# A change to a kernel

A Trainium2 kernel in raw Bass. Each change is traced through the code before it is run; then its result is given, and at the end why.

## The inputs

From the reference program:

~~~python
D_MODEL = 1024
BATCH = 1
SEQ = 256
DEPTH = 2
HEAD_DIM = 64
ROPE_DIM = HEAD_DIM // 4
ROPE_THETA = 500000.0
NORM_EPS = 1e-6
Q_BLOCK = 128
SCALE = HEAD_DIM ** -0.5
NEG = -1e30
FORCE = 1e9
NSA_HEADS = 5
CMP_BLOCK = 32
CMP_STRIDE = 16
CMP_HIDDEN = 128
SLC_BLOCK = 64
SLC_TOPN = 16
WIN = 512
DSA_HEADS = 5
IDX_HEADS = 8
IDX_DIM = 32
IDX_ROPE_DIM = IDX_DIM // 4
DSA_TOPK_MAX = 256
DIL_PAIRS = ((128, 1), (512, 4), (2048, 16))
DIL_HEADS_PER_GROUP = 2
DIL_HEADS = len(DIL_PAIRS) * DIL_HEADS_PER_GROUP
DIL_KEYS = DIL_PAIRS[0][0] // DIL_PAIRS[0][1] + 1
D_MIX = (NSA_HEADS + DSA_HEADS + DIL_HEADS) * HEAD_DIM
D_FF = 2816
CONV_WIDTH = 3
IN_SPLITS = (
    NSA_HEADS * HEAD_DIM,
    HEAD_DIM, HEAD_DIM,
    HEAD_DIM, HEAD_DIM,
    HEAD_DIM, HEAD_DIM,
    3 * NSA_HEADS,
    DSA_HEADS * HEAD_DIM, HEAD_DIM, HEAD_DIM,
    IDX_HEADS * IDX_DIM, IDX_DIM, IDX_HEADS,
    DIL_HEADS * HEAD_DIM, DIL_HEADS * HEAD_DIM, DIL_HEADS * HEAD_DIM,
)
DEPTH_2 = 1
def setup_inputs(seed=0):
    out = dict(first_inputs(seed))
    for name, value in second_inputs(seed + 1).items():
        if name != "x":
            out[name + "_2"] = value
    return out
def setup_inputs(seed=0):
    import zlib
    import numpy as np
    out = dict(_drawn_inputs(seed))
    spreads = {}
    factors = {'cmp_pos': 4.847,
     'conv_b': 3.905,
     'lru_b_a_2': 64.0,
     'lru_b_x_2': 52.181,
     'hgrn_norm_2': 3.982,
     'lru_conv_b_2': 4.097}
    for name, (base, spread) in spreads.items():
        noise = np.random.default_rng([zlib.crc32(name.encode()), seed]).standard_normal(out[name].shape)
        drawn = base * np.exp(spread * noise) if base else spread * noise
        out[name] = jnp.asarray(drawn.astype(out[name].dtype))
    for name, factor in factors.items():
        out[name] = (out[name] * factor).astype(out[name].dtype)
    return out
~~~

## The kernel

This version passes the check below. Parts that the changes do not touch are left out, as marked.

~~~python
from contextlib import ExitStack
from itertools import zip_longest
import numpy as np
import concourse.bass as bass
from concourse import mybir
F32 = mybir.dt.float32
F32R = mybir.dt.float32r
BF16 = mybir.dt.bfloat16
ALU = mybir.AluOpType
ACT = mybir.ActivationFunctionType
AX = mybir.AxisListType
D = 1024
L = 256
# ... lines 14 to 29 left out
def second_layout():
    at, n = {}, 0
    for name, w in (("lp", 8), ("lcw", 8), ("lcb", 2), ("psc", 2),
# ... lines 33 to 56 left out
def stream_plan():
    plan = []
    for l in range(2):
# ... lines 60 to 65 left out
        for j in range(11):
            plan += [("f", l, "up", j, 0, CH), ("f", l, "up", 11 + j, 0, CH)]
# ... lines 68 to 80 left out
    for j in range(16):
        plan.append(("f", 2, "up", j, 0, CH))
# ... lines 83 to 104 left out
    def wait_ge(self, sem, value):
        if self.seen.get(sem.name, 0) < value:
            self.e.wait_ge(sem, value)
            self.seen[sem.name] = value
# ... lines 109 to 113 left out
def program(nc, wst, prm, msk, prm2, gains, lvl, xt, x, out):
    ctx = ExitStack()
    with ctx:
# ... lines 117 to 121 left out
        tile_at = {entry[1:5]: m for m, entry in enumerate(plan)}
# ... lines 123 to 180 left out
        norm_of = {n: nscr[i % 2] for i, n in enumerate(
            [("n1", 0), ("n2", 0), ("n1", 1), ("n2", 1), "final", ("mp", 2), "post1", ("lp", 2), "post2"])}
# ... lines 183 to 252 left out
        (hi, squares, diag, hh_done, proj0, qk_a, gate_exp, relu, tanh_h, exped, pt_a, last_v, ce_turned, mix_hh, act,
         ff_low, ff_cc, ff_tanh, gh_done, gated, normed_a) = act_all = signals(
            SQ, "hi squares diag hh_done proj0 qk_a gate_exp relu tanh_h exped pt_a last_v ce_turned mix_hh act "
# ... lines 256 to 363 left out
        TURNB = {"n1": ((2, 3), (4, 5)), "n2": ((2, 3), (6, 7)), "mp": ((2, 3), (0, 1)), "lp": ((2, 3), (4, 5))}
# ... lines 365 to 368 left out
        def stream_ready(n, t, h):
# ... lines 370 to 372 left out
            if name == "lp":
# ... lines 374 to 392 left out
        def tensor_program(e):
# ... lines 394 to 425 left out
            def tokens_half(m, t, bank, k0, first, last, ready, high_first=None, between=None,
# ... lines 427 to 432 left out
                for k in ks:
                    high, low = source(k0 + k)
# ... lines 435 to 438 left out
                    e.matmul(o, high[:, s], wh[:, k, :], start=first and k == 0, stop=False)
                    mm = e.matmul(o, high[:, s], wl[:, k, :], start=False, stop=False)
# ... lines 441 to 452 left out
                    for t in range(2):
                        s, o = slice(128 * t, 128 * t + 128), PB[banks[t]][:, :]
                        bank_free(banks[t])
                        for k in (2 * pair, 2 * pair + 1):
                            q.wait_ge(*(hi[m] if k == 3 else hi["quarter", k]))
                            q.wait_ge(*ready[k])
                            e.matmul(o, hh[:, k, s], wh[:, k, :], start=k == 0, stop=False)
                            e.matmul(o, hl[:, k, s], wh[:, k, :], start=False, stop=False)
                for t in range(2):
                    s, o = slice(128 * t, 128 * t + 128), PB[banks[t]][:, :]
                    for k in range(4):
                        q.wait_ge(*(lo_v[m] if k == 3 else lo_v["quarter", k]))
                        mm = e.matmul(o, hh[:, k, s], wl[:, k, :], start=False, stop=False)
                    mm.then_inc(*(used(m) if t else half_used(m)))
            def weights_high_first(m, bank, k0, pieces, ready):
                wh, wl = (w.rearrange("p (k c) -> p k c", k=4) for w in parts(m))
                o = PB[bank][:, :]
                for k in range(4):
                    q.wait_ge(*pieces[k // 2])
                    q.wait_ge(*ready[k0 + k])
                    e.matmul(o, hh[:, k0 + k, 0:128], wh[:, k, :], start=False, stop=False)
                    e.matmul(o, hl[:, k0 + k, 0:128], wh[:, k, :], start=False, stop=False)
                q.wait_ge(*lo_of(m)[m])
                for k in range(4):
                    mm = e.matmul(o, hh[:, k0 + k, 0:128], wl[:, k, :], start=False, stop=k == 3)
                mm.then_inc(*half_used(m))
            def by_tokens(m, banks, k0, first, last, ready, **source):
                for t in range(2):
                    tokens_half(m, t, banks[t], k0, first, last, ready, **source)
            def features(m, bank, j, k0, k1, ready):
                wh, wl = (w.rearrange("p (k c) -> p k c", k=8) for w in parts(m))
                if k0 == 0 and j == 0:
                    weights_ready(m)
                    bank_free(bank)
                o = PB[bank][:, j * L:j * L + L]
                s = slice(j * 128, j * 128 + 128)
                for k in range(k0, k1):
                    q.wait_ge(*ready[k])
                    e.matmul(o, wh[:, k, s], hh[:, k, :], start=k == 0, stop=False)
                    e.matmul(o, wh[:, k, s], hl[:, k, :], start=False, stop=False)
                    mm = e.matmul(o, wl[:, k, s], hh[:, k, :], start=False, stop=k == 7)
                if k1 == 8:
                    mm.then_inc(*(used(m) if j else half_used(m)))
            def features_high_first(m, bank, ready, high):
                wh, wl = (w.rearrange("p (k c) -> p k c", k=8) for w in parts(m))
                weights_ready(m)
                bank_free(bank)
                o = PB[bank][:, 0:L]
                for k in range(8):
                    q.wait_ge(*high[k // 2])
                    e.matmul(o, wh[:, k, 0:128], hh[:, k, :], start=k == 0, stop=False)
                    e.matmul(o, wl[:, k, 0:128], hh[:, k, :], start=False, stop=False)
                for k in range(8):
                    q.wait_ge(*ready[k])
                    mm = e.matmul(o, wh[:, k, 0:128], hl[:, k, :], start=False, stop=k == 7)
                mm.then_inc(*half_used(m))
            def by_features(m, bank, ready):
                for j in range(2):
                    features(m, bank, j, 0, 8, ready)
            def wide_features(m, bank, j, k0, k1, ready):
                wh, wl = (w.rearrange("p (k c) -> p k c", k=8) for w in parts(m))
                if k0 == 0:
                    if j == 0:
                        weights_ready(m)
                    bank_free(bank)
                s = slice(j * 128, j * 128 + 128)
                both, high = PB[bank][:, :], PB[bank][:, 0:L]
                for k in range(k0, min(k1, 7)):
                    q.wait_ge(*ready[k])
                    e.matmul(both, wh[:, k, s], hb2[:, k, :, :].rearrange("p i q -> p (i q)"), start=k == 0, stop=False)
                    e.matmul(high, wl[:, k, s], hh[:, k, :], start=False, stop=False)
                if k1 == 8:
                    q.wait_ge(*ready[7])
                    e.matmul(high, wl[:, 7, s], hh[:, 7, :], start=False, stop=False)
                    mm = e.matmul(both, wh[:, 7, s], hb2[:, 7, :, :].rearrange("p i q -> p (i q)"), start=False, stop=True)
                    mm.then_inc(*(used(m) if j else half_used(m)))
            def wide_by_k(m, banks, ready, high):
                behind = 2
                wh, wl = (w.rearrange("p (k c) -> p k c", k=8) for w in parts(m))
                blocks = [(slice(j * 128, j * 128 + 128), PB[banks[j]]) for j in range(2)]
                weights_ready(m)
                for i in range(8 + behind):
                    if i < 8:
                        q.wait_ge(*high[i // 2])
                        for s, b in blocks:
                            e.matmul(b[:, 0:L], wl[:, i, s], hh[:, i, :], start=False, stop=False)
                    k = i - behind
                    if k >= 0:
                        q.wait_ge(*ready[k])
                        for j, (s, b) in enumerate(blocks):
                            mm = e.matmul(b[:, :], wh[:, k, s], hb2[:, k, :, :].rearrange("p i q -> p (i q)"), start=False,
                                          stop=k == 7)
                            if k == 7:
                                mm.then_inc(*(used(m) if j else half_used(m)))
            def wide(m, banks, ready):
                wh, wl = (w.rearrange("p (k c) -> p k c", k=8) for w in parts(m))
                blocks = [(slice(j * 128, j * 128 + 128), PB[banks[j]]) for j in range(2)]
                q.wait_ge(*hi[m])
                for (s, b), bank in zip(blocks, banks):
                    bank_free(bank)
                    for k in range(7):
                        q.wait_ge(*ready[k])
                        e.matmul(b[:, :], wh[:, k, s], hb2[:, k, :, :].rearrange("p i q -> p (i q)"), start=k == 0, stop=False)
                q.wait_ge(*ready[7])
                q.wait_ge(*lo_of(m)[m])
                for s, b in blocks:
                    for k in range(8):
                        e.matmul(b[:, 0:L], wl[:, k, s], hh[:, k, :], start=False, stop=False)
                for j, (s, b) in enumerate(blocks):
                    mm = e.matmul(b[:, :], wh[:, 7, s], hb2[:, 7, :, :].rearrange("p i q -> p (i q)"), start=False, stop=True)
                    mm.then_inc(*(used(m) if j else half_used(m)))
            def down(m, j, last):
                wh, wl = (w.rearrange("p (k c) -> p k c", k=2) for w in parts(m))
                weights_ready(m)
                q.wait_ge(*gl_done[m])
                if j == 0:
                    for b in range(4, 8):
                        bank_free(b)
                for t in range(2):
                    s = slice(128 * t, 128 * t + 128)
                    for k in range(2):
                        ah, al = gh[:, j % 2, k, s], gl[:, j % 2, k, s]
                        for n in range(2):
                            o = PB[DOWNB[t, n]][:, :]
                            c = slice(512 * n, 512 * n + 512)
                            e.matmul(o, ah, wh[:, k, c], start=j == 0 and k == 0, stop=False)
                            e.matmul(o, ah, wl[:, k, c], start=False, stop=False)
                            mm = e.matmul(o, al, wh[:, k, c], start=False, stop=last and k == 1)
                    mm.then_inc(*(used(m) if t else half_used(m)))
            def down_quarter(l, t, n):
                j = LAST_DOWN[l]
                m = tile_at[l, "down", j, 0]
                wh, wl = (w.rearrange("p (k c) -> p k c", k=2) for w in parts(m))
                weights_ready(m)
                q.wait_ge(*gl_done[m])
                s, c, o = slice(128 * t, 128 * t + 128), slice(512 * n, 512 * n + 512), PB[DOWNB[t, n]][:, :]
                for k in range(2):
                    e.matmul(o, gh[:, j % 2, k, s], wh[:, k, c], start=False, stop=False)
                    e.matmul(o, gh[:, j % 2, k, s], wl[:, k, c], start=False, stop=False)
                    mm = e.matmul(o, gl[:, j % 2, k, s], wh[:, k, c], start=False, stop=k == 1)
                mm.then_inc(*(used(m) if t and n else half_used(m, t, n)))
                if l < 2:
                    free[DOWNB[t, n]] = x_new[("down", l), t, n]
            def spread_scales(n, bank):
                l = n[1]
                q.wait_ge(*ones_set[min(l, 1)])
                bank_free(bank)
                for t in range(2):
                    q.wait_ge(*diag[n, t])
                    mm = e.matmul(PB[bank][:, 128 * t:128 * t + 128], ones, PT[:, 0, 128 * t:128 * t + 128], start=True, stop=True)
                mm.then_inc(*spread(l))
                free[bank] = dve[l, "spread"]
            def layer(l):
                n1 = [hl_done[("n1", l), k] for k in range(8)]
                if l == 0:
                    keep_warm(5, 3)
                def project(b, k, banks):
                    by_tokens(tile_at[l, "in", b, k], banks, 4 * k, k == 0, k == 1, n1)
                    if k:
                        free[banks[0]], free[banks[1]] = proj(l, b, 0), proj(l, b, 1)
                def evicted(b):
                    q.wait_ge(*proj(l, b, 0))
                    q.wait_ge(*proj(l, b, 1))
                def transposed(first, last):
                    q.wait_ge(s_ident, 16)
                    for n in range(first, last + 1):
                        b = PAIRB[n]
# ... lines 620 to 653 left out
                if l:
                    tokens_half(first, 0, 0, 0, True, False, n1, [hh_done[("n1", l), b] for b in range(4)])
# ... lines 656 to 682 left out
                a0, u0 = tile_at[l, "up", 0, 0], tile_at[l, "up", 11, 0]
# ... lines 684 to 693 left out
                for j in range(11):
                    if j:
                        wide(tile_at[l, "up", j, 0], (0, 1), n2)
                        wide(tile_at[l, "up", 11 + j, 0], (2, 3), n2)
# ... lines 698 to 912 left out
            def second_block():
                n = ("mp", 2)
                raw_high, raw_low = [hh_done[n, b] for b in range(4)], [hl_done[n, k] for k in range(8)]
                high, mp = [hh_done["in", b] for b in range(4)], [hl_done["in", k] for k in range(8)]
# ... lines 917 to 927 left out
                features_high_first(first, 6, mp, high)
# ... lines 929 to 1003 left out
                    bank_free(6 + i)
                    for f in range(2):
                        mm = e.matmul(PB[6 + i][:, 256 * f:256 * f + 256], wm[:, f, :], xc[:, f, :], start=True, stop=True)
                    mm.then_inc(*mm_small(name))
                    free[6 + i] = act[name]
                proj(7, 3, dve["conv out"])
                proj(8, 0, act["conv in"])
                proj(9, 1, dve["conv prod"])
                def pool_mixed():
                    pw = par2("pw").rearrange("p (f c) -> p f c", f=2)
                    q.wait_ge(*dve["pool diff"])
                    bank_free(6)
                    for f in range(2):
                        mm = e.matmul(PB[6][:, 256 * f:256 * f + 256], pw[:, f, :], s2[:, f, :], start=True, stop=True)
                    mm.then_inc(*mm_small("pool"))
                    free[6] = act["pool out"]
                def gate(n, qq):
                    half, c = divmod(qq, 2)
                    banks = [gate_bank(n, half, t) for t in range(2)]
                    by_tokens(tile_at[2, "gate", BRANCHES[n], qq], banks, 4 * c, c == 0, c == 1, mp)
                    if c:
                        for t in range(2):
                            free[banks[t]] = gated[n, half, t]
                def branch(n, half):
                    m = branch_tile(n, half)
                    c = 0 if n else 1024 * half
                    wh, wl = (w[:, c:c + 1024].rearrange("p (k c) -> p k c", k=2) for w in parts(m))
                    weights_ready(m)
                    q.wait_ge(*gl_done["y", n])
                    for t in range(2):
                        b, s = branch_bank(n, half, t), slice(128 * t, 128 * t + 128)
                        bank_free(b)
                        for kk in range(2):
                            e.matmul(PB[b][:, :], gh[:, n % 2, kk, s], wh[:, kk, :], start=kk == 0, stop=False)
                            e.matmul(PB[b][:, :], gh[:, n % 2, kk, s], wl[:, kk, :], start=False, stop=False)
                            mm = e.matmul(PB[b][:, :], gl[:, n % 2, kk, s], wh[:, kk, :], start=False, stop=kk == 1)
                        signal, key = branch_summed(n, half, t)
                        mm.then_inc(*signal(*key))
                        free[b] = b_used[n, half, t]
                def merged_turned(half):
                    for t in range(2):
                        q.wait_ge(*b_used[3, half, t, "sum"])
                        for i in range(4):
                            b, c = MERGEB[half][i // 2], 512 * half + 128 * i
                            if t == 0 and i % 2 == 0:
                                bank_free(b)
                            mm = e.transpose(PB[b][:, i % 2 * L + 128 * t:i % 2 * L + 128 * t + 128], MT[:, t, c:c + 128], ident)
                            if t and i % 2:
                                mm.then_inc(*mm_small("merged", 2 * half + i // 2))
                                free[b] = b_used["merged", 2 * half + i // 2]
                for n in range(4):
                    for half in range(2):
                        for qq in gates_of(n == 0, half):
                            gate(n, qq)
                            if n == 0 and qq == 0:
                                pool_mixed()
                            if deep:
                                step = deep.pop(0)
                                if step:
                                    step()
                            if n == 3 and qq == 2:
                                merged_turned(0)
                        branch(n, half)
                merged = [b_used["merged", k // 2] for k in range(8)]
                for k in range(2):
                    for n in range(2):
                        by_tokens(tile_at[2, "out", n, k], (4 + n, 6 + n), 4 * k, k == 0, k == 1, merged,
                                  source=lambda f: tuple(v[:, f % 2, :] for v in merged_at(f // 2)))
                        if k == n == 0:
                            merged_turned(1)
                for (t, n), b in DOWNB.items():
                    free[b] = b_used["post1", t, n]
                lp = [hl_done[("lp", 2), k] for k in range(8)]
                turn_half(("lp", 2), 0, 0)
                turn_half(("lp", 2), 1, 0)
                cleared(0, 1)
                turn_half(("lp", 2), 0, 1)
                turn_half(("lp", 2), 1, 1)
                for j in range(16):
                    b = 2 * (j % 2)
# ... lines 1084 to 1090 stand in the diff
                for t in range(2):
                    for n in range(2):
                        down_quarter(2, t, n)
            layer(0)
            layer(1)
            second_block()
        def scalar_program(e):
            q = SQ
            def split(m):
                if m is None:
                    return
                w = plan[m][5]
                q.wait_ge(*landed(m))
                if slot_before(m) is not None:
                    q.wait_ge(*used[slot_before(m)])
                e.activation(whi[:, split_slot(m), 0:w], raw[:, m % RAW, 0:w], ACT.Copy).then_inc(*hi(m))
            def ahead(*tile):
                split(two_on(*tile))
            def square(n, t, h):
                q.wait_ge(*stream_ready(n, t, h))
                e.activation(squared(n, t, h), X[:, t, 512 * h:512 * h + 512], ACT.Square, scale=1.0 / 32,
                             accum_out=norm_of[n][:, 2 * t + h:2 * t + h + 1]).then_inc(*squares(n, t, h))
            def square_half(n, h):
                for t in range(2):
                    square(n, t, h)
            def high_half(n, h, gain):
                q.wait_ge(s_prm, 16)
                for b in (2 * h, 2 * h + 1):
                    q.wait_ge(*turned[n, b])
                    for i in range(2):
# ... lines 1121 to 1127 stand in the diff
                    q.wait_ge(*powed[n, t])
                    e.activation(PT[:, 0, 128 * t:128 * t + 128], ident, ACT.Copy,
                                 scale=norm_of[n][:, 6 + t:7 + t]).then_inc(*diag(n, t))
            def layer(l):
                def project(b, t, bank):
                    c0, w = BLOCKS[b]
                    q.wait_ge(*(used if t else half_used)[tile_at[l, "in", b, 1]])
                    q.wait_ge(*powed[("n1", l), t])
                    e.activation(P[:, t, c0:c0 + w], PB[bank][:, 0:w], ACT.Copy,
                                 scale=norm_of["n1", l][:, 6 + t:7 + t]).then_inc(*proj0(l, b, t))
                def transposed(n):
                    b = PAIRB[n]
                    q.wait_ge(*mm_qk[l, n])
                    for i, (c, w, scale, copies) in enumerate(turn_pairs[n]):
                        for slot, r0, r1, rows in copies:
                            a = e.activation(QT[r1:r1 + rows, slot, :], PB[b][r0:r0 + rows, i * L:i * L + L], ACT.Copy,
                                             scale=scale)
                    a.then_inc(*qk_a(l, n))
                def indexer(t):
                    n = 128 * (t + 1)
                    q.wait_ge(*mm_idx[l, t])
                    for h in range(4):
                        if h >= 2:
                            q.wait_ge(*scored[l, t, h - 2])
                        elif t == 0:
                            q.wait_ge(*scored[l, 1, h + 2])
                        e.activation(rl[:, h % 2, 0:2 * n], PB[4 + h][:, 0:2 * n], ACT.Relu,
                                     scale=0.0625).then_inc(*relu(l, t, h))
                def high_laid(h):
                    q.wait_ge(s_first, 16)
                    q.wait_ge(s_xt[h], 16)
                    for b in (2 * h, 2 * h + 1):
                        for k in (2 * b, 2 * b + 1):
                            a = e.activation(hh[:, k, :], scaled[:, k, :], ACT.Copy, scale=par("n10")[:, k:k + 1])
                        a.then_inc(*hh_done(("n1", 0), b))
                def split_halves(m):
                    for c in range(0, CH, 1024):
                        q.wait_ge(*(landed(m) if c or m > 1 else (s_half[m], 16)))
                        e.activation(whi[:, m, c:c + 1024], raw[:, m, c:c + 1024],
                                     ACT.Copy).then_inc(*(hi(m) if c else hi("half", m)))
                if l == 0:
                    high_laid(0)
                    for k in range(4):
                        s = slice(512 * k, 512 * k + 512)
                        q.wait_ge(*(landed(0) if k >= 2 else (s_half[0], 16)))
                        e.activation(whi[:, 0, s], raw[:, 0, s], ACT.Copy).then_inc(*(hi(0) if k == 3 else hi("quarter", k)))
                    high_laid(1)
                    split_halves(1)
                    split_halves(2)
                    q.wait_ge(*hl_done[("n1", 0), 7])
                    for t, h in ((0, 0), (0, 1), (1, 0)):
                        square(("n1", 0), t, h)
                    project(0, 0, 0)
                    ahead(l, "in", 0, 1)
                else:
                    ahead(0, "down", 10, 0)
                    square_half(("n1", 1), 0)
                    high_half(("n1", 1), 0, par("n11"))
                    square_half(("n1", 1), 1)
                    high_half(("n1", 1), 1, par("n11"))
                    ahead(l, "in", 0, 0)
                    ahead(l, "in", 0, 1)
                    project(0, 0, 0)
                for t in range(2):
                    q.wait_ge(*proj(l, 0, t))
                e.activation(gs, P[:, :, C_G:C_G + 15], ACT.Exp, scale=-1.0).then_inc(*gate_exp(l))
                ahead(l, "in", 1, 0)
                transposed(1)
                transposed(3)
                ahead(l, "in", 1, 1)
                project(1, 0, 2)
                indexer(1)
                ahead(l, "in", 4, 0)
                transposed(5)
                indexer(0)
                ahead(l, "in", 4, 1)
                project(4, 0, 0)
                transposed(7)
                attention(l, transposed, project)
                ahead(l, "out", 0, 1)
# ... lines 1208 to 1219 left out
                for j in range(11):
                    ahead(l, "up", j, 0)
                    for i in range(2):
                        q.wait_ge(*(used if i else half_used)[tile_at[l, "up", j, 0]])
# ... lines 1224 to 1226 left out
                    ahead(l, "up", 11 + j, 0)
# ... lines 1228 to 1236 left out
                    for i in range(2):
                        q.wait_ge(*(used if i else half_used)[tile_at[l, "up", 11 + j, 0]])
# ... lines 1239 to 1362 left out
            def second_block():
# ... lines 1364 to 1372 left out
                for b in range(4):
                    q.wait_ge(*dve["scaled", b])
                    q.wait_ge(*used[tile_at[2, "tok", 0, b // 2]])
                    e.activation(hh[:, 2 * b:2 * b + 2, :], scaled[:, 2 * b:2 * b + 2, :], ACT.Copy).then_inc(*hh_done("in", b))
# ... lines 1377 to 1486 left out
                def merged_high(half):
                    for b in (2 * half, 2 * half + 1):
                        q.wait_ge(*mm_small["merged", b])
                        e.activation(merged_at(b)[0], halves(MERGEB[half][b % 2]), ACT.Copy,
                                     scale=0.5).then_inc(*hh_done("merged", b))
# ... lines 1492 to 1497 left out
                                going = next(deep, "end") != "end"
                            if n == 0 and qq == 0:
                                q.wait_ge(*mm_small["pool"])
                                q.wait_ge(*dve["pool diff"])
                                for f in range(2):
                                    a = e.activation(s4[:, f, :], PB[6][:, 256 * f:256 * f + 256], ACT.Copy,
                                                     scale=psc[:, f:f + 1])
                                a.then_inc(*act("pool out"))
                                q.wait_ge(*q.prev)
                                keep_y(1, s4)
                            if n == 3 and qq == 3:
                                merged_high(0)
                            for t in range(2) if qq % 2 else ():
                                q.wait_ge(*(used if t else half_used)[tile_at[2, "gate", k, qq]])
                                if n >= 2:
                                    q.wait_ge(*(b_used[0, qq // 2, t] if n == 2 else b_used[1, qq // 2, t, "sum"]))
                                e.activation(GT[:, n % 2, t, 512 * (qq // 2):512 * (qq // 2) + 512],
                                             PB[gate_bank(n, qq // 2, t)][:, :], ACT.Tanh,
                                             scale=0.5).then_inc(*gated(n, qq // 2, t))
                            if (n, qq) == (1, 3):
                                going = next(deep, "end") != "end"
                        if n or half:
                            ahead(2, "branch", k, half if n else 0)
                        if n == 1 and half:
                            q.wait_ge(*dve["lru out"])
                            keep_y(2, th[:, :, :])
                ahead(2, "out", 0, 0)
                merged_high(1)
                ahead(2, "out", 1, 0)
                ahead(2, "out", 0, 1)
                summed_by = lambda t, n: (used if t else half_used)[tile_at[2, "out", n, 1]]
                post_square("post1", 0, 0, summed_by)
                post_square("post1", 1, 0, summed_by)
                ahead(2, "out", 1, 1)
                post_square("post1", 0, 1, summed_by)
                post_square("post1", 1, 1, summed_by)
                n = ("lp", 2)
                high_half(n, 0, par2("lp"))
                high_half(n, 1, par2("lp"))
                for j in range(16):
                    ahead(2, "up", j, 0)
                    if j == 0:
                        square_half(n, 0)
                        square_half(n, 1)
                    z = (cc, th)[j % 2][:, :, :]
                    q.wait_ge(*ff_glu[2, j])
                    if j >= 2:
                        q.wait_ge(*used[tile_at[2, "down", j - 2, 0]])
                    e.activation(gh[:, j % 2, :, :], z, ACT.Copy).then_inc(*gh_done(tile_at[2, "down", j, 0]))
                    if j:
                        ahead(2, "down", j - 1, 0)
                ahead(2, "down", 15, 0)
                for t in range(2):
                    for c in range(2):
                        post_square("post2", t, c, lambda t, n: last_down(2, t, n))
            q.wait_ge(*dve["half"])
            e.activation(nscr[1], half, ACT.Copy).then_inc(*act("first"))
            layer(0)
            layer(1)
            second_block()
        def vector_program(e):
            q = VQ
            def split(m):
                if m is None or on_pool(m):
                    return
                w = plan[m][5]
                q.wait_ge(*hi[m])
                if slot_before(m) is not None:
                    q.wait_ge(*used[slot_before(m)])
                e.tensor_tensor(wlo[:, split_slot(m), 0:w], raw[:, m % RAW, 0:w], whi[:, split_slot(m), 0:w].bitcast(F32),
                                ALU.subtract).then_inc(*lo_v(m))
            def ahead(*tile):
                split(two_on(*tile))
            def mean(n, t):
                z = norm_of[n]
                e.scalar_tensor_tensor(z[:, 4 + t:5 + t], z[:, 2 * t:2 * t + 1], 1e-6, z[:, 2 * t + 1:2 * t + 2], ALU.add,
                                       ALU.add).then_inc(*mean_sq(n, t))
            def means(n):
                for t in range(2):
                    for h in range(2):
# ... lines 1578 to 1586 stand in the diff
                low_part(n, 2 * h, gain)
                low_part(n, 2 * h + 1, gain)
            def summed(l, j, i, dst):
                if l < 2:
                    q.wait_ge(*ff_low[l, j, i])
                    e.tensor_tensor(dst, PB[i][:, 0:L], dst, ALU.add).then_inc(*ff_sum(l, j, i))
                    return
                q.wait_ge(*(used if i else half_used)[tile_at[l, "up", j, 0]])
                e.tensor_reduce(dst, PB[2 * (j % 2) + i][:, :].rearrange("p (h q) -> p q h", h=2), AX.X,
                                ALU.add).then_inc(*ff_sum(l, j, i))
            def add_out(l, t, n):
                m, xs = tile_at[l, "out", n, 1], X[:, t, 512 * n:512 * n + 512]
                q.wait_ge(*(used if t else half_used)[m])
                e.tensor_tensor(xs, xs, PB[OUTB[t, n]][:, :], ALU.add).then_inc(*x_new(("out", l), t, n))
            def add_down(l, t, n):
                xs = X[:, t, 512 * n:512 * n + 512]
                q.wait_ge(*last_down(l, t, n))
                q.wait_ge(*powed[("n2", l), t])
                e.scalar_tensor_tensor(xs, PB[DOWNB[t, n]][:, :], norm_of["n2", l][:, 6 + t:7 + t], xs, ALU.mult,
                                       ALU.add).then_inc(*x_new(("down", l), t, n))
            def decay():
                lam = par("lam")
                ab, z, z2, p, sp = lam6
                q.wait_ge(*act["lam"])
                e.tensor_scalar(z2, z, 2.0, None, ALU.add).then_inc(*dve())
                q.wait_ge(*q.prev)
                e.reciprocal(z2, z2).then_inc(*dve())
                q.wait_ge(*q.prev)
                e.tensor_tensor(z, z, z2, ALU.mult).then_inc(*dve())
                q.wait_ge(*q.prev)
                e.tensor_tensor(z2, z, z, ALU.mult).then_inc(*dve())
                q.wait_ge(*q.prev)
                e.tensor_scalar(p, z2, 1.0 / 19, 1.0 / 17, ALU.mult, ALU.add).then_inc(*dve())
                for n in (15, 13, 11, 9, 7, 5, 3, 1):
                    q.wait_ge(*q.prev)
                    e.tensor_tensor(p, p, z2, ALU.mult).then_inc(*dve())
                    q.wait_ge(*q.prev)
                    e.tensor_scalar(p, p, 1.0 / n, None, ALU.add).then_inc(*dve())
                q.wait_ge(*q.prev)
                e.scalar_tensor_tensor(p, p, 2.0, z, ALU.mult, ALU.mult).then_inc(*dve())
                q.wait_ge(*q.prev)
                e.tensor_scalar(ab, lam, -1.0, 0.0, ALU.mult, ALU.max).then_inc(*dve())
                q.wait_ge(*q.prev)
                e.tensor_tensor(sp, ab, p, ALU.add).then_inc(*dve())
                q.wait_ge(*q.prev)
                e.tensor_scalar(sp, sp, -4.0, None, ALU.mult)
                e.tensor_scalar(hb[:, 0:2], par("lba"), 0.5, None, ALU.mult)
                e.tensor_scalar(hb[:, 2:4], par("lbx"), 0.5, None, ALU.mult).then_inc(*dve("half biases"))
            def layer(l):
                def project(b, bank):
                    c0, w = BLOCKS[b]
                    q.wait_ge(*used[tile_at[l, "in", b, 1]])
                    q.wait_ge(*powed[("n1", l), 1])
                    e.tensor_scalar(P[:, 1, c0:c0 + w], PB[bank][:, 0:w], norm_of["n1", l][:, 7:8], None,
                                    ALU.mult).then_inc(*proj1(l, b))
                def transposed(n):
                    b = PAIRB[n]
                    q.wait_ge(*mm_qk[l, n])
                    for i, (c, w, scale, copies) in enumerate(turn_pairs[n]):
                        for slot, r0, r1, rows in copies:
                            v = e.tensor_scalar(QT[r1:r1 + rows, slot, :], PB[b][r0:r0 + rows, i * L:i * L + L], scale, None,
                                                ALU.mult)
                    v.then_inc(*qk_v(l, n))
                def indexer(t):
                    n = 128 * (t + 1)
                    for h in range(4):
                        q.wait_ge(*relu[l, t, h])
                        for i in range(2):
                            wc = P[:, t, C_IW + h + 4 * i:C_IW + h + 4 * i + 1]
                            src = rl[:, h % 2, i * n:i * n + n]
                            if h or i:
                                q.wait_ge(*q.prev)
                            if h + i == 0:
                                v = e.tensor_scalar(sc[:, t, 0:n], src, wc, None, ALU.mult)
                            else:
                                v = e.scalar_tensor_tensor(sc[:, t, 0:n], src, wc, sc[:, t, 0:n], ALU.mult, ALU.add)
                            v.then_inc(*(scored(l, t, h) if i else dve()))
                    q.wait_ge(*q.prev)
                    q.wait_ge(s_msk, 16)
                    e.tensor_tensor(sc[:, t, 128 * t:128 * t + 128], sc[:, t, 128 * t:128 * t + 128], causal,
# ... lines 1667 to 1687 left out
                def low_laid(h):
                    for b in (2 * h, 2 * h + 1):
                        q.wait_ge(*hh_done[n1, b])
# ... lines 1691 to 1883 left out
                for j in range(11):
                    ahead(l, "up", j, 0)
# ... lines 1886 to 1894 left out
                    ahead(l, "up", 11 + j, 0)
# ... lines 1896 to 1923 left out
            def attention(l):
# ... lines 1925 to 1984 left out
                def mixed(b):
                    high, low = mixed_at(b)
                    q.wait_ge(*mix_hh[l, b])
                    e.tensor_tensor(low, PB[4 + b][:, :].rearrange("p (k q) -> p k q", k=2), high.bitcast(F32),
# ... lines 1989 to 2013 left out
            def second_block():
# ... lines 2015 to 2057 left out
                for b in range(4):
                    q.wait_ge(*dve["scaled", b])
                    q.wait_ge(*hh_done["in", b])
# ... lines 2061 to 2257 left out
                def merged_low(half):
                    for b in (2 * half, 2 * half + 1):
                        high, low = merged_at(b)
                        q.wait_ge(*hh_done["merged", b])
                        e.scalar_tensor_tensor(low, halves(MERGEB[half][b % 2]), 0.5, high.bitcast(F32), ALU.mult,
# ... lines 2263 to 2307 left out
                n = ("lp", 2)
                low_half(n, 0, par2("lp"))
                low_half(n, 1, par2("lp"))
                ahead(2, "out", 1, 1)
                zl = norm_of[n]
                for j in range(16):
                    ahead(2, "up", j, 0)
                    if j == 1:
# ... lines 2316 to 2320 left out
                        v.then_inc(*dve("lp"))
# ... lines 2322 to 2332 left out
                for t in range(2):
                    post_gain("post2", t, 0, 48)
                    q.wait_ge(*squares["post2", t, 1])
                    q.wait_ge(*dve["lp"])
# ... lines 2337 to 2411 left out
        def sync_program(e):
# ... lines 2413 to 2440 left out
            second = tile_at[1, "up", 2, 0]
            outer = tiles_before(tile_at[2, "out", 0, 0])
            ffn = tiles_before(tile_at[2, "up", 0, 0])
            for m in range(RAW, NT):
                if m == RAW:
                    e.dma_start(mskt[:, :, :], msk).then_inc(s_msk, 16)
                if m == tile_at[0, "up", 0, 0]:
# ... lines 2448 to 2473 left out
def second_weights(inputs, name, j, k):
# ... lines 2475 to 2488 left out
    if name == "up":
        return w["w_up"][:, 256 * j:256 * j + 256].reshape(8, 128, 256)
    return w["w_down"][256 * j:256 * j + 256].reshape(2, 128, 1024)
def lay_weights(inputs, plan):
# ... lines 2493 to 2511 left out
    for m, (_, l, name, j, k, w) in enumerate(plan):
# ... lines 2513 to 2522 left out
        elif name == "up":
# ... lines 2524 to 2573 left out
def lay_second(inputs):
# ... lines 2575 to 2580 left out
    put("lp", g["norm_mlp_pre"].reshape(8, 128).T)
# ... lines 2582 to 2621 left out
~~~

## The check

Each version is built for the chip and then run in the instruction-level simulator with its race detector on. The run must end, and the outputs must be finite and agree with the reference within bounds. A version can fail by a data race, a semaphore race, a deadlock, NaN or inf, wrong values, a read of memory that it has not written, or a refusal by the build. The simulator fills memory that was never written with NaN and refuses most reads of bytes that still belong to an earlier tile. The race detector takes semaphore waits and drains, with what follows from them, as order. Queue order serves between TensorE's matmuls and transposes, except in the row-tile case below; on another engine it does not order a compute instruction's write after an earlier compute instruction's read, whatever the distance. It also counts as data races, when nothing orders them, two engines on one PSUM bank and 32-partition quadrant, reads included; two matmuls from different row tiles of one tiling mode into one bank and quadrant; and two Pool instructions in which different Q7 cores both read or both write the same 16 partitions, the cores being counted from each operand's start partition. A wait on an engine's compute instruction covers its earlier compute instructions. Most reads of SBUF or PSUM bytes last written under another tensor's name are refused, padding included.

## Change 1, to the kernel above

~~~diff
--- before.py
+++ after.py
@@ -1084,7 +1084,7 @@
                     if j:
                         wide(tile_at[2, "up", j, 0], (b, b + 1), lp)
                     else:
-                        wide_by_k(tile_at[2, "up", 0, 0], (0, 1), lp, [hh_done[("lp", 2), b] for b in range(4)])
+                        wide_by_k(tile_at[2, "up", 0, 0], (0, 1), lp, [hh_done[("lp", 2), "column", k] for k in range(8)])
                     free[b], free[b + 1] = ff_sum[2, j, 0], ff_sum[2, j, 1]
                     if j:
                         down(tile_at[2, "down", j - 1, 0], j - 1, False)
@@ -1121,7 +1121,10 @@
                         k = 2 * b + i
                         a = e.activation(hh[:, k, :], PB[TURNB[n[0]][h][b % 2]][:, i * L:i * L + L], ACT.Copy,
                                          scale=gain[:, k:k + 1])
-                    a.then_inc(*hh_done(n, b))
+                        if n[0] == "lp":
+                            a.then_inc(*hh_done(n, "column", k))
+                    if n[0] != "lp":
+                        a.then_inc(*hh_done(n, b))
             def diagonal(n):
                 q.wait_ge(s_ident, 16)
                 for t in range(2):
@@ -1578,9 +1581,12 @@
                         q.wait_ge(*squares[n, t, h])
                     mean(n, t)
             def low_part(n, b, gain):
-                q.wait_ge(*hh_done[n, b])
+                if n[0] != "lp":
+                    q.wait_ge(*hh_done[n, b])
                 for i in range(2):
                     k = 2 * b + i
+                    if n[0] == "lp":
+                        q.wait_ge(*hh_done[n, "column", k])
                     e.scalar_tensor_tensor(hl[:, k, :], PB[TURNB[n[0]][b // 2][b % 2]][:, i * L:i * L + L], gain[:, k:k + 1],
                                            hh[:, k, :].bitcast(F32), ALU.mult, ALU.subtract).then_inc(*hl_done(n, k))
             def low_half(n, h, gain):
~~~

### Trace

1. The diff, hunk by hunk.
 - Hunk 1: `wide_by_k` for `tile_at[2, "up", 0, 0]` gets eight signals `hh_done[("lp", 2), "column", k]` as `high`, where it had four per-pair signals. Banks 0 and 1, `hh`, `wl`.
 - Hunk 2: in `high_half` on the scalar queue, for "lp" each `activation` into `hh[:, k, :]` increments its own signal, and the pair signal goes. It reads the `TURNB` banks.
 - Hunk 3: in `low_part` on the vector queue, for "lp" the wait on pair `b` becomes a wait on column `k` inside the loop. It reads the same `TURNB` banks, `hh[:, k, :]`, and writes `hl[:, k, :]`.

2. Names and counts. ACT increments `hh_done(n, "column", k)` with n = ("lp", 2). The two calls `high_half(n, 0, ...)` and `high_half(n, 1, ...)` take b = 0,1 then 2,3, so k = 0..7, each once. The waits use key `("lp", 2), "column", k`, the same one. Keys such as `hi["quarter", k]` already have this form. The body of `signals` is left out, but every waited key printed in the diff has a producer. No missing producer shows, so a hang is not indicated here.

3. `wide_by_k` by hand. Its printed body is outside the diff and still says `q.wait_ge(*high[i // 2])`.
 - i=0: waits column 0, reads `hh[:, 0, :]`. Matched.
 - i=1: waits `high[0]`, column 0, and reads `hh[:, 1, :]`. Column 1 is written by the next ACT instruction, with nothing for it waited on. k = -1, so no `ready` wait has run.
 - i=3: waits `high[1]`, column 1. By then i=2 has waited `ready[0]`; the read of column 3 precedes the i=3 `ready[1]` wait.
 - i=7: waits column 3, with `ready[4]` already taken at i=6, and reads column 7.

 Formerly `high[i // 2]` named the pair holding column i; now it names the wrong column from i=1 on.

4. Could an earlier tensor wait cover column 1? A wait on a later ACT instruction would. `weights_ready(m)` and `cleared(0, 1)` have unseen bodies. The printed scalar order issues `ahead(2, "out", 0, 1)` and `ahead(2, "out", 1, 1)` before `high_half(n, 0, ...)`; the next, `ahead(2, "up", 0, 0)`, comes after. If `two_on` means two tiles on in the plan, up 0 is split from `ahead(2, "out", 0, 1)`, ahead of the column activations, and its `hi` signal covers none of them. `two_on` is not printed, so this stays strongly likely rather than closed.

5. Hunks 2 and 3 together on PSUM. `TURNB["lp"]` is ((2, 3), (4, 5)). For h=0, b=0 both columns are in bank 2: k=0 in columns 0:256, k=1 in 256:512.
 - ACT: `activation(hh[:, 0, :], PB[2][:, 0:256])`, increments column 0; then `activation(hh[:, 1, :], PB[2][:, 256:512])`, increments column 1.
 - DVE: waits column 0, then `scalar_tensor_tensor(hl[:, 0, :], PB[2][:, 0:256], ...)`; waits column 1, then reads `PB[2][:, 256:512]`.

 Does anything order DVE's k=0 read against ACT's k=1 read? DVE's wait reaches only the column 0 activation. ACT between the two activations has no wait; its only waits are `s_prm` and `turned[n, b]` before the pair. Both span all partitions, hence the same quadrants. The Trainium skill's PSUM page says two engines on one bank and quadrant collide even for reads, disjoint columns included, and the check counts that as a data race. Before, the wait on `hh_done[n, b]` put DVE after both ACT reads.

6. Do other pairs repeat it? b=1: bank 3, k=2 and 3; b=2: bank 4, k=4 and 5; b=3: bank 5, k=6 and 7. DVE's even column is unordered against ACT's odd column each time. DVE's odd column follows ACT's odd one and is sound. The n1, n2 and mp paths keep the pair signal and do not change.

7. Remaining readers. `wide` for j≥1 waits `ready[k]`, that is `hl_done`, which follows each column's `hh` write through DVE's wait, so all eight are covered. Operand shapes and memories are unchanged, so nothing for the build to refuse.

8. Weighing. The bank conflict in step 5 rests wholly on printed lines and holds on every schedule of waits: ACT's odd-column read of banks 2 to 5 against DVE's even-column read. Step 3's read of `hh[:, 1, :]` is a second unordered access of the same class. Stale `hh` could give wrong values, but the detector should report the race first. The forecast is a data race.

Verdict before the run: it fails with a data race (chance of passing: 2 in 100).

### Result

The version failed with a data race.

~~~text
PsumBankConflict: PSUM bank conflict (core 0): DVE READ(pb2) and the earlier Activation READ(pb2) both use PSUM bank 2, partitions 0-31, and nothing orders them: the earlier instruction is Activation instruction #671 and engine DVE is only synchronized with Activation instructions through #670.
Prior Instruction I-7553 : ACT Activation out=[dt.float32r@hb2_set+512:[[4096, 128], [1, 256]]] in=[dt.float32@pb2_set+256:[[512, 128], [1, 256]], 0, dt.float32@PQ_set+1:[[10880, 128], [1, 1]], 0] func=ActivationFunctionType.Copy  update:S[hh_done]++1
Current Instruction I-9800 : DVE TensorScalarPtr wait:S[hh_done]>=29 out=[dt.float32r@hb2_set+256:[[4096, 128], [1, 256]]] in=[dt.float32@pb2_set:[[512, 128], [1, 256]], dt.float32@PQ_set:[[10880, 128], [1, 1]], dt.float32@hb2_set:[[4096, 128], [1, 256]]] op0=AluOpType.mult reverse0=False op1=AluOpType.subtract reverse1=False apply_transpose=False is_tensor_scalar_addr=False is_scalar_tensor_tensor=True is_tensor_tensor_scan=False negate_second_output=False  update:S[hl_done]++1
~~~

## Trying a fix

Step 5 found it: instruction I-9800 is DVE's even-column read of `pb2`, synchronized through #670; I-7553, #671, is ACT's odd-column read at `pb2_set+256`. Step 6 extends it to banks 3 to 5. DVE must wait for the odd column; step 3's `high[i // 2]` also needs mending.

~~~diff
--- before.py
+++ after.py
@@ -534,5 +534,5 @@
                 for i in range(8 + behind):
                     if i < 8:
-                        q.wait_ge(*high[i // 2])
+                        q.wait_ge(*high[i * len(high) // 8])
                         for s, b in blocks:
                             e.matmul(b[:, 0:L], wl[:, i, s], hh[:, i, :], start=False, stop=False)
@@ -1582,10 +1582,7 @@
                     mean(n, t)
             def low_part(n, b, gain):
-                if n[0] != "lp":
-                    q.wait_ge(*hh_done[n, b])
+                q.wait_ge(*(hh_done[n, "column", 2 * b + 1] if n[0] == "lp" else hh_done[n, b]))
                 for i in range(2):
                     k = 2 * b + i
-                    if n[0] == "lp":
-                        q.wait_ge(*hh_done[n, "column", k])
                     e.scalar_tensor_tensor(hl[:, k, :], PB[TURNB[n[0]][b // 2][b % 2]][:, i * L:i * L + L], gain[:, k:k + 1],
                                            hh[:, k, :].bitcast(F32), ALU.mult, ALU.subtract).then_inc(*hl_done(n, k))
~~~

DVE's wait on column 2b + 1 also covers ACT's even column, so both reads of the bank precede DVE. For eight signals, `i * len(high) // 8` is i, so TensorE waits for the column it reads; for four it stays `i // 2`, which protects any left-out caller. Every signal already exists. The remaining risk is a left-out line that relied on TensorE having waited for a whole pair, which seems small. Chance of passing: 91 in 100.

The patched version passed the check.

The run confirms that the patched version passes; it was not run on a chip. The patch cures the fault: DVE reads the bank only after both of ACT's reads. It gives up DVE's start on the even column during ACT's odd one, while TensorE keeps its waits per column. Whether a left-out line calls `wide_by_k` with four signals is not shown. No run tested the `high` hunk alone.

## Why change 1 failed

The deciding rule comes from the message and from the Trainium skill's PSUM page: two different engines on one bank and quadrant collide, reads against reads and disjoint columns included. Before the change, the wait on `hh_done[n, b]` put both vector reads after both ACT reads.

A chip would be harmed when the reads overlap: the page measured a collision error and mostly wrong data for ScalarE-read against VectorE-read.

The second fault, which this run did not report and which step 4 leaves strongly likely, falls under another rule: a read of `hh[:, i, :]` on TensorE needs a wait that covers ACT's write of column i, and a wait on an earlier column's signal does not cover it.

The trace in hindsight. The forecast was right, and steps 5 and 6 decided it. Recounted: banks 2, 3, 4 and 5 for the four pairs, eight column signals, and `high[i // 2]` wrong from i=1, with column 3 waited for at i=7.

The waits and reads of step 3 are printed, but whether a wait in an unprinted body covers those columns is what step 4 left open, and no run has reported the fault; in the patched version each read has its own column's wait. Step 4 rested on the unprinted bodies of `two_on`, `weights_ready` and `cleared`, and said so for all three; the result does not settle it. Step 2's doubt about producers is settled for the patched version, which ran to the end with the same column increments.

To carry over. When one signal for a pair of PSUM reads is split into a signal per column, check whether both columns share a bank and a quadrant, because nothing may then order the other engine's early read against the second read. Also check every consumer that indexes the signal list by pair, such as `high[i // 2]`.
